# A change to a kernel

A Trainium2 kernel in raw Bass. Each change is traced through the code before it is run; then its result is given, and at the end why.

## The inputs

From the reference program:

~~~python
D_MODEL = 1024
BATCH = 1
SEQ = 512
DEPTH = 1
CHUNK = 64
Q_BLOCK = 128
NORM_EPS = 1e-5
POOL_WIDTH = D_MODEL // 2
POOL_WINDOWS = (2, 4, 8, 16)
POOL_GROUPS = len(POOL_WINDOWS)
POOL_GROUP_DIM = POOL_WIDTH // POOL_GROUPS
DIFF_HEADS = 4
DIFF_HEAD_DIM = 64
DIFF_V_DIM = 2 * DIFF_HEAD_DIM
DIFF_WIDTH = DIFF_HEADS * DIFF_V_DIM
QK_WIDTH = DIFF_HEADS * 2 * DIFF_HEAD_DIM
MIX_WIDTH = POOL_WIDTH + DIFF_WIDTH
IN_WIDTH = POOL_WIDTH + 2 * QK_WIDTH + DIFF_WIDTH
ROT_DIM = DIFF_HEAD_DIM // 4
ROPE_THETA = 500000.0
MEM_LEN = 256
X_HEADS = 4
X_HEAD_DIM = D_MODEL // X_HEADS
N_EXPERTS = 32
TOP_K = 4
D_EXPERT = D_MODEL
SWIGLU_ALPHA = 1.702
SWIGLU_LIMIT = 7.0
EXPERT_BLOCK = 128
HEAD_DIM = 64
RWKV_HEADS = 12
RWKV_WIDTH = RWKV_HEADS * HEAD_DIM
DECAY_LORA = 64
ICLR_LORA = 64
GATE_LORA = 128
ATTN_GROUPS = ((128, 1), (512, 4), (2048, 16))
HEADS_PER_GROUP = 4
ATTN_HEADS = HEADS_PER_GROUP * len(ATTN_GROUPS)
ATTN_WIDTH = ATTN_HEADS * HEAD_DIM
ATTN_BLOCK = 128
def setup_inputs(seed=0):
    out = dict(first_inputs(seed))
    for name, value in second_inputs(seed + 1).items():
        if name != "x":
            out[name + "_2"] = value
    return out
def setup_inputs(seed=0):
    import zlib
    import numpy as np
    out = dict(_drawn_inputs(seed))
    spreads = {}
    factors = {'lambda_k2': 5.774,
     'xattn_norm_g': 8.0,
     'mem_norm_g': 6.171,
     'b_gu': 32.221,
     'b_down': 35.615,
     'g_post_mix_2': 3.784,
     'w2_2': 8.0,
     'lnx_w_2': 4.282,
     'lnx_b_2': 8.0,
     'g_pre_ffn_2': 2.891,
     'g_post_ffn_2': 3.934,
     'ffn_norm_g': 4.378,
     'b_router': 6.622}
    for name, (base, spread) in spreads.items():
        noise = np.random.default_rng([zlib.crc32(name.encode()), seed]).standard_normal(out[name].shape)
        drawn = base * np.exp(spread * noise) if base else spread * noise
        out[name] = __import__('jax').numpy.asarray(drawn.astype(out[name].dtype))
    for name, factor in factors.items():
        out[name] = (out[name] * factor).astype(out[name].dtype)
    return out
~~~

## The kernel

This version passes the check below. Parts that the changes do not touch are left out, as marked.

~~~python
import math
from contextlib import ExitStack, nullcontext
import concourse.bass as bass
from concourse import mybir
from concourse.alu_op_type import AluOpType as ALU
F32 = mybir.dt.float32
F32R = mybir.dt.float32r
BF16 = mybir.dt.bfloat16
I32 = mybir.dt.int32
U32 = mybir.dt.uint32
ACT = mybir.ActivationFunctionType
AX = mybir.AxisListType
P = 128
D = 1024
KD = D // P
S = 512
NT = S // P
# ... lines 18 to 23 left out
HD = 64
# ... lines 25 to 27 left out
E = 32
TOPK = 4
ROUND = 32
NQ = P // ROUND
NR = 3
CAP = NR * ROUND
QD = D // NQ
# ... lines 35 to 41 left out
NSLOT = 6
# ... lines 43 to 65 left out
RWKV_TILES = [("w", 0), ("g", 0)]
# ... lines 67 to 70 left out
class Ring:
    def __init__(self, nc, ctx, units):
        self.buf = ctx.enter_context(nc.sbuf_tensor("weight_ring", [P, NSLOT, SLOT], F32))
        self.landed = [ctx.enter_context(nc.semaphore(f"weights_landed{i}")) for i in range(NSLOT)]
        self.used = ctx.enter_context(nc.semaphore("weights_used"))
        self.units = units
        self.hold = len(units)
        self.next_load = 0
        self.next_use = 0
        self.elsewhere = 0
    def slot(self, u, src):
        cols = src.shape[-1] * (src.shape[1] if len(src.shape) == 3 else 1)
        dst = self.buf[:, u % NSLOT, 0:cols]
# ... lines 84 to 102 left out
class Machine:
    def __init__(self, nc, ctx, dram, units):
        self.nc, self.dram, self.ctx = nc, dram, ctx
        self.ring = Ring(nc, ctx, units)
        self.psum = ctx.enter_context(nc.psum_tensor("psum", [P, 8, 512], F32))
        self.ps = [self.psum[:, i, :] for i in range(8)]
        self.X = ctx.enter_context(nc.sbuf_tensor("X", [P, NT, D], F32))
        self.cols = ctx.enter_context(nc.sbuf_tensor("cols", [P, NCOLS], F32))
        self.ident = ctx.enter_context(nc.sbuf_tensor("ident", [P, P], F32))
        self.subln = ctx.enter_context(nc.sbuf_tensor("subln_scaled", [P, 1], F32))[:, :]
        self.waited = self.sem("pool_waited")
        self.counts = {}
        self.sems = {}
        self.names = 0
# ... lines 117 to 119 left out
    def sem(self, name):
        return self.ctx.enter_context(self.nc.semaphore(name))
# ... lines 122 to 132 left out
    def row(self, name, part=P):
        o, n = ROWS[name]
        return self.dram["rows"][0:1, o:o + n].to_broadcast([part, n])
class Signal:
    def __init__(self, m, name):
        self.sem, self.base = m.named(name)
        self.m, self.name = m, name
    def at(self, n):
        return self.base + n
    def end(self, n):
        self.m.counts[self.name] = self.base + n
def stage_signals(m, *names):
    return [Signal(m, n) for n in names]
def norm(m, st, src, nt, eps, xn, width=D, row=None, gate=None, dst=None, parts=None, scale=None, shift=None,
         spill=None, out=None, split=None):
    nc, ps = m.nc, m.ps
    tmp = st.enter_context(nc.sbuf_tensor(m.name("norm_stats"), [P, 4, nt], F32))
    squares, mean, root, scaled, turned, loaded, rowed, stored, whole, rounded = stage_signals(
        m, "norm_squares", "norm_mean", "norm_root", "norm_scaled", "norm_turned", "row_loaded",
        "norm_rowed", "norm_stored", "norm_whole", "norm_rounded")
# ... lines 153 to 258 left out
    def __init__(self, m, buffers, ahead=0, widths=None, places=None):
        self.m, self.first, self.widths = m, m.ring.next_use + ahead, widths
        self.places = {} if places is None else places
        self.taken = 0
        self.high, self.low = buffers
        self.rounded, self.ready = stage_signals(m, "weights_rounded", "weights_split")
# ... lines 265 to 271 left out
        before = self.places[i][1] if i in self.places else i - 2
# ... lines 273 to 291 left out
        shape = lambda z: z[:, 0:k * cols].rearrange("p (k n) -> p k n", k=k)
        return tuple(shape(z) for z in self.parts_of(i)[2:4])
# ... lines 294 to 296 left out
    def end(self, n):
        self.rounded.end(n), self.ready.end(n)
# ... lines 299 to 444 left out
    N = DH * NT
    sb = lambda name, shape: st.enter_context(nc.sbuf_tensor(name, shape, F32))
    mask, sc, a, aT = sb("mask_diff", [P, S]), sb("scores", [P, 2, 2, S]), sb("weights", [P, 2, S]), sb("weights_T", [P, 2, S])
    o, sq, stat, small = sb("o", [P, N, P]), sb("o_squares", [P, N, P]), sb("stats", [P, N, 2, 4]), sb("o_stats", [P, 4, N])
# ... lines 449 to 581 left out
    done, freed, fetched, squares, mean, root, scaled, turned, rounded = stage_signals(
        m, "tile_done", "tile_freed", "tokens_loaded", "norm_squares", "norm_mean", "norm_root", "norm_scaled", "norm_turned",
        "norm_rounded")
# ... lines 585 to 660 left out
    done, freed, squares, mean, root, scaled, turned, rounded, parted = stage_signals(
        m, "tile_done", "tile_freed", "norm_squares", "norm_mean", "norm_root", "norm_scaled", "norm_turned", "norm_rounded", "x_parted")
# ... lines 663 to 784 left out
def cross_attention(m, st, q, kT, vm, o, split):
    nc, ps = m.nc, m.ps
    N = XH * NT
    scale = XD ** -0.5
    sb = lambda name, shape: st.enter_context(nc.sbuf_tensor(name, shape, F32))
    p, pT, stat = sb("x_probs", [P, 4, MEM]), sb("x_probs_T", [P, 2, MT, S]), sb("x_stats", [P, N, 4])
# ... lines 791 to 794 left out
    with nc.Block() as block:
# ... lines 796 to 834 left out
        def _(act):
            for i in range(N + 5):
                if i < N:
# ... lines 838 to 840 left out
                    nc.scalar.activation(p[:, i % 4, :], ps[i % 4][:, 0:MEM], ACT.Exp, bias=stat[:, i, 1:2], scale=scale,
                                         accum_out=stat[:, i, 2:3]).then_inc(expd.sem, 1)
# ... lines 843 to 880 left out
class SplitBiases:
    def __init__(self, m, full, bias):
        self.m, self.bias = m, bias
        self.full = full
        self.loaded, self.step = stage_signals(m, "biases_loaded", "small_step")
# ... lines 886 to 889 left out
    def split(self, pool):
        Q, full, bias, loaded, step = self.m.nc.gpsimd, self.full, self.bias, self.loaded, self.step
# ... lines 892 to 931 left out
def experts(m, st, lists, members, late, bias, eye, table, hidden, listing):
    nc, ps, ring = m.nc, m.ps, m.ring
    sb = lambda name, shape, dt=F32: st.enter_context(nc.sbuf_tensor(name, shape, dt))
    x, xT, hT = sb("expert_x", [P, NR, QD]), sb("expert_xT", [P, NR, KD, ROUND]), sb("expert_hT", [P, NR, KD, ROUND])
    g, u, s, y = (sb(n, [P, NR, QD]) for n in ("gate", "up", "sigmoid", "expert_y"))
    more = sb("more_weights", [P, EXTRA, SLOT])
    sel = sb("sel_gu", [96, ROUND], BF16)
# ... lines 939 to 946 stand in the diff
        m, "lists_filled", "tables_loaded", "turned", "av_done", "av_copied", "soft_step", "combined")
    lists_made, = stage_signals(m, "masked")
    index_step, index_ready, x_ready, gu_done, gate_ready, gu_freed, sig_done, gate_scaled, h_step, h_ready, \
        down_done, y_copied, y_stored, sel_ready, onehot, listed = stage_signals(
            m, "pool_done", "index_ready", "x_ready", "gu_done", "gate_ready", "gu_freed", "sigmoid_done", "gate_scaled",
# ... lines 952 to 958 stand in the diff
    N = LOOP * E
    LAST = E - 1
# ... lines 961 to 963 left out
    def landing(n):
        i, before = n % SLOTS, n // SLOTS
        if i < NSLOT:
            return ring.landed[(U0 + i) % NSLOT], 16 * ((U0 + i) // NSLOT + 1 + before)
        return more_landed[i - NSLOT].sem, more_landed[i - NSLOT].at(16 * (1 + before))
    raw = expert_units(m.dram)
    with nc.Block() as block:
        @block.sync
        def _(sp):
            def load(n, src, late=None):
                if late is not None or n >= SLOTS:
                    sp.wait_ge(ring.used, U0 + n - SLOTS + 1 if late is None else late + U0 + n - SLOTS + 1)
                elif n < NSLOT:
                    sp.wait_ge(ring.used, U0 + n - NSLOT + 1)
                src = unit_rows(src)
                sp.dma_start(slot(n).rearrange("p (c n) -> p c n", c=2) if len(src.shape) == 3 else slot(n), src).then_inc(landing(n)[0], 16)
# ... lines 980 to 990 left out
        def _(pool):
# ... lines 992 to 996 left out
            pool.wait_ge(index_ready.sem, index_ready.at(1))
            gather()
            pool.wait_ge(lists_made.sem, lists_made.at(1))
            for t in range(NT):
                for k in range(TOPK):
                    nc.gpsimd.indirect_dma_start(listing, bass.IndirectOffsetOnAxis(ap=late.rows[:, t, k:k + 1], axis=0), late.pairs[:, t, k, :], None,
# ... lines 1003 to 1014 stand in the diff
            def landed(n, e=None):
                sem, count = landing(n)
# ... lines 1017 to 1021 left out
            def gate_up(n0, e, loop=None, half_way=lambda: None):
                for k in range(GUN):
# ... lines 1024 to 1031 left out
                    for j in range(NR):
                        if k == 0:
                            pe.wait_ge(x_ready.sem, e * NR + x_ready.at(j + 1))
# ... lines 1035 to 1041 left out
            def down(n0, e, loop=None):
                for k in range(DNN):
                    w = landed(n0 + k, loop)
                    for r in range(2):
                        for j in range(NR):
                            if k == 0 and r == 0:
                                pe.wait_ge(h_ready.sem, e * NR + h_ready.at(j + 1))
                                if j == 0 and not (isinstance(e, int) and e == 0):
                                    pe.wait_ge(y_copied.sem, e + y_copied.at(0))
# ... lines 1051 to 1056 left out
            def make_list(e):
                pe.wait_ge(onehot.sem, e + onehot.at(1))
                list_rows(nc, ps[6], oc, tok).then_inc(listed.sem, 1)
# ... lines 1060 to 1066 left out
            down(GUN + GUN, LAST - 1, LAST)
            down(N - DNN, LAST)
# ... lines 1069 to 1071 left out
        def _(act):
            def sigmoid(e):
                act.wait_ge(bias_done.sem, e + bias_done.at(1))
# ... lines 1075 to 1095 stand in the diff
            def next_index(n):
                dve.wait_ge(listed.sem, n + listed.at(1))
                V.tensor_reduce(lf[:, :], ps[6][:, 0:2 * NR].rearrange("p (j n) -> p j n", n=2), AX.X, ALU.add).then_inc(index_step.sem, 1)
                dve.wait_ge(index_step.sem, n + index_step.at(1))
                V.tensor_scalar(ix[:, :], lf[:, :], float(NQ), quarter[:, :], ALU.mult, ALU.add).then_inc(index_ready.sem, 1)
            def marks(e):
                mark_ranks(nc, oc, iota, members, e).then_inc(onehot.sem, 1)
            def mark(e):
                V.tensor_scalar(sel[:, :], eye[:, e].to_broadcast([96, ROUND]), 1.0, None, ALU.mult).then_inc(sel_ready.sem, 1)
            def turn_x(e):
                for j in range(NR):
                    dve.wait_ge(gathered[j].sem, e * 16 + gathered[j].at(16))
                    V.transpose(xT[:, j, :, :].rearrange("p k s -> p (k s)"), x[:, j, :]).then_inc(x_ready.sem, 1)
            def leave_banks(e):
                if not (isinstance(e, int) and e == 0):
                    dve.wait_ge(h_ready.sem, e * NR + h_ready.at(0))
# ... lines 1112 to 1114 left out
                V.tensor_tensor(g[:, :, :], gate_up_banks[:, :, 0:QD], share(0), ALU.add).then_inc(gate_step.sem, 1)
                V.tensor_tensor(u[:, :, :], gate_up_banks[:, :, QD:2 * QD], share(1), ALU.add).then_inc(gu_freed.sem, 1)
# ... lines 1117 to 1120 left out
            def swiglu(e):
                dve.wait_ge(sig_done.sem, e + sig_done.at(1))
                V.tensor_tensor(g[:, :, :], g[:, :, :], s[:, :, :], ALU.mult).then_inc(gate_scaled.sem, 1)
                dve.wait_ge(up_step.sem, e + up_step.at(1))
                dve.wait_ge(gate_scaled.sem, e + gate_scaled.at(1))
# ... lines 1126 to 1138 stand in the diff
            next_index(0)
            marks(slice(2, 3))
            late.make(dve, lists_made)
# ... lines 1142 to 1146 left out
            next_index(1)
            leave_banks(1)
            turn_x(2)
# ... lines 1150 to 1156 stand in the diff
                leave_banks(e)
                turn_x(e + 1)
                mark(bass.ds(e + 1, 1))
# ... lines 1160 to 1162 left out
            leave_banks(LAST)
            swiglu(LAST)
            copy_y(LAST - 1)
            turn_h(LAST)
# ... lines 1167 to 1174 stand in the diff
        z.end(16 * (N // SLOTS))
def moe_exit(m, members, bias, eye, flag, dense, gates, slots, table, table_over, hidden, place, x, scale, shift, rr, Z, split):
    nc, ps = m.nc, m.ps
# ... lines 1178 to 1184 stand in the diff
    gT, bd = at(136, "gates_T", [S]), at(138, "b_down", [512])
    rowb, stat = at(124, "norm_row", [D]), at(140, "norm_stats", [NT, 8])
    w, xo, xT, hT, g, u, s = at(92, "w", [SLOT]), at(16, "x", [D]), at(20, "xT", [KD, P]), at(108, "hT", [KD, P]), \
        at(112, "gate", [D]), at(116, "up", [D]), at(120, "sigmoid", [D])
    y, oc, sel, iota = at(8, "y", [D]), at(12, "onehot", [NT, P], BF16), at(13, "sel", [P], BF16), at(13.5, "iota", [P])
    tokf, tok, ix, lf = at(14, "tok_f", [2 * NT]), at(14.25, "tok", [2 * NT], BF16), at(14.5, "index", [1], I32), at(14.75, "list", [1])
# ... lines 1191 to 1196 left out
    loaded, onehot, listed, index_ready, gathered, x_turned, x_ready, w_in, w_out, gu_done, sw, sig, h_turned, hT_ready, \
        y_copied, y_stored, prep = stage_signals(
            m, "tables_loaded", "over_onehot", "over_listed", "over_index", "over_gathered", "over_turned", "over_x_ready",
            "over_w_landed", "over_w_used", "over_gu", "over_swiglu", "over_sigmoid", "over_h_turned", "over_hT",
            "over_y_copied", "over_stored", "over_prepared")
    ordered, = stage_signals(m, "over_ordered")
    added, weighed, squares, mean, root, scaled, turned, whole_made, rounded, over_added, diagonal, summed, cleared, dense_turned, dense_copied, shifted, over_tables = stage_signals(
# ... lines 1204 to 1212 stand in the diff
    y_stored.base += 1
    def when(eng):
        return eng.If(eng.value_load(flag[0:1, 0:1], min_val=0, max_val=1) == 1)
# ... lines 1216 to 1221 stand in the diff
            with when(sp):
                sp.dma_start(iota[:, :], m.const("iota")).then_inc(over_tables.sem, 16)
                sp.dma_start(tokf[:, :], m.const("tok")).then_inc(over_tables.sem, 16)
                for r in range(R1 - R0):
                    with sp.Fori(0, E) as e:
                        i = e + r * E
                        for q in range(nw):
                            sp.wait_ge(w_out.sem, i * nw + w_out.at(q))
                            if q < GUN:
                                src = m.dram["w_gu"][bass.ds(e, 1), q * P:(q + 1) * P, :].rearrange("a p n -> p (a n)")
                                dst = w[:, :]
                            else:
                                o = (q - GUN) * 2 * P
                                src = m.dram["w_down"][bass.ds(e, 1), o:o + 2 * P, :].rearrange("a (c p) n -> p (a c) n", p=P)
                                dst = w[:, :].rearrange("p (c n) -> p c n", c=2)
                            sp.dma_start(dst, src).then_inc(w_in.sem, 16)
                        sp.wait_ge(y_copied.sem, i + 1)
                        sp.dma_start(table_over[bass.ds(e, 1), r * P:(r + 1) * P, :].rearrange("a p n -> p (a n)"),
# ... lines 1240 to 1249 stand in the diff
                with pool.Fori(0, (R1 - R0) * E) as i:
                    pool.wait_ge(index_ready.sem, i + 1)
                    pool.sem_inc(m.waited, 1)
                    nc.gpsimd.indirect_dma_start(xo[:, :], None, hidden, bass.IndirectOffsetOnAxis(ap=ix[:, 0:1], axis=0)
                                                 ).then_inc(gathered.sem, 16)
                pool.wait_ge(y_stored.sem, y_stored.at(16 * E * (R1 - R0)))
# ... lines 1256 to 1262 left out
        def _(pe):
# ... lines 1264 to 1269 left out
            with when(pe):
                with pe.Fori(0, (R1 - R0) * E) as i:
                    pe.wait_ge(onehot.sem, i + 1)
# ... lines 1273 to 1303 left out
                for h in range(2):
                    q = slice(32 * h, 32 * h + 32)
                    T.matmul(ps[4 + 2 * (t % 2) + h][:, :], gT[q, t * P:(t + 1) * P], bd[q, :], start=True, stop=False)
# ... lines 1307 to 1313 stand in the diff
                last.then_inc(summed.sem, 1)
            pe.wait_ge(cleared.sem, cleared.at(1))
            pe.wait_ge(loaded.sem, loaded.at(48))
# ... lines 1317 to 1334 left out
        def _(act):
# ... lines 1336 to 1342 left out
            with when(act):
                with act.Fori(0, (R1 - R0) * E) as i:
                    act.wait_ge(gathered.sem, i * 16 + 16)
                    nc.scalar.copy(by_quarters(g[:, :]), xo[:, :].rearrange("p (q k c) -> p k q c", q=NQ, c=ROUND)).then_inc(ordered.sem, 1)
                    act.wait_ge(x_turned.sem, i + 1)
                    nc.scalar.copy(flat(xT), wide(6)).then_inc(x_ready.sem, 1)
# ... lines 1349 to 1352 left out
                    act.wait_ge(w_out.sem, i * nw + w_out.at(nw))
                    act.wait_ge(y_stored.sem, i * 16 + y_stored.at(0))
                    nc.scalar.copy(y[:, :], wide(4)).then_inc(y_copied.sem, 1)
# ... lines 1356 to 1362 stand in the diff
                for k in range(4):
                    last = nc.scalar.activation(whole[t][:, k * P:(k + 1) * P], ps[b][:, k * P:(k + 1) * P], ACT.Identity,
                                                scale=scale[:, k:k + 1], bias=shift[:, k:k + 1])
                last.then_inc(whole_made.sem, 1)
            def high_parts(t):
                for h in range(2):
                    made = (whole_made, shifted)[h]
                    act.wait_ge(made.sem, made.at(t + 1))
                    nc.scalar.copy(x_high[:, 4 * h:4 * h + 4, t * P:(t + 1) * P],
                                   whole[t][:, 512 * h:512 * h + 512].rearrange("p (k s) -> p k s", k=4)).then_inc(rounded.sem, 1)
# ... lines 1373 to 1390 left out
        def _(dve):
            V = nc.vector
            with when(dve):
# ... lines 1394 to 1397 left out
                for r in range(R1 - R0):
                    with dve.Fori(0, E) as e:
# ... lines 1400 to 1403 left out
                        dve.wait_ge(listed.sem, i + 1)
                        V.tensor_reduce(lf[:, :], ps[6][:, 0:2], AX.X, ALU.add).then_inc(prep.sem, 1)
                        dve.wait_ge(prep.sem, i * 2 + (prep.at(2) + 2) + r)
                        V.tensor_copy(ix[:, :], lf[:, :]).then_inc(index_ready.sem, 1)
# ... lines 1408 to 1416 left out
                    V.tensor_scalar(iota[:, :], iota[:, :], float(P), None, ALU.add).then_inc(prep.sem, 1)
                    dve.wait_ge(prep.sem, r * (2 * E + 1) + prep.at(2) + 2 * E + 1)
                for i in range(N):
                    t, k = i // TOPK, i % TOPK
# ... lines 1421 to 1423 left out
                    V.scalar_tensor_tensor(m.X[:, t, :], over[i % 4][:, :], gates[:, 1, t, k:k + 1], m.X[:, t, :],
                                           ALU.mult, ALU.add).then_inc(over_added.sem, 1)
                dve.wait_ge(over_added.sem, over_added.at(N))
            V.memset(lf[:, :], 0.0).then_inc(cleared.sem, 1)
# ... lines 1428 to 1435 stand in the diff
                dve.wait_ge(added.sem, added.at(2 * t + 1))
                b = 4 + 2 * (t % 2)
# ... lines 1438 to 1480 left out
class Modulation:
    def __init__(self, m, st, out, half):
        self.m, self.out, self.half = m, out, half
        sb = lambda name, shape: st.enter_context(m.nc.sbuf_tensor(m.name(name), shape, F32))
        self.silu_c, self.row, self.ones = sb("silu_c", [P, KD, 32]), sb("mod_row", [P, 2, UC]), sb("mod_ones", [P, 1])
        self.silu, self.made, self.copied, self.turned, self.step, self.cleared = stage_signals(
            m, "silu_done", "mod_made", "mod_copied", "mod_turned", "mod_step", "mod_cleared")
# ... lines 1488 to 1519 left out
        m, V, h = self.m, self.m.nc.vector, self.half
# ... lines 1521 to 1529 left out
def project_attention(m, st, x, split, qk, v, Z, rr, masks, kept_X):
    nc, ps = m.nc, m.ps
    sb = lambda name, shape, dt=F32: st.enter_context(nc.sbuf_tensor(name, shape, dt))
    rot, cs, sn, t1, t2 = sb("rot2", [P, P]), sb("cos2", [P, S]), sb("sin2", [P, S]), sb("rot2_a", [P, S]), sb("rot2_b", [P, S])
    done, freed, loaded, step, partner, roped = stage_signals(
        m, "tile_done", "tile_freed", "tables_loaded", "rope_step", "partner_used", "rot_done")
# ... lines 1536 to 1615 left out
def dilated_attention(m, st, qk, v, oT, kept, masks, mod, split, room):
    nc, ps = m.nc, m.ps
    N = 2 * NT
    sb = lambda name, shape, dt=F32: st.enter_context(nc.sbuf_tensor(name, shape, dt))
    sc, stat = room[0], sb("dil_stats", [P, N, 3, 2])
# ... lines 1621 to 1623 left out
    scored, masked, maxed, expd, combined, turned, turned_out, made, out_copied, vs, stored = stage_signals(
# ... lines 1625 to 1635 left out
    before = [sum(parts[:i]) for i in range(N + 1)]
# ... lines 1637 to 1755 left out
    sb = lambda name, shape, dt=F32: st.enter_context(nc.sbuf_tensor(name, shape, dt))
# ... lines 1757 to 1759 left out
    sw, cs, before, a, W, Winv, Wprev, t1 = [m.X[:, i // 2, i % 2 * S:(i % 2 + 1) * S] for i in range(8)]
    loaded, done, scaled, low_rank, shifted, tanhed, rated, factored, scanned, parted, squared, rooted, raised, product, \
        summed, totalled, kept, weighed, step, pair_done, even_stored, odd_stored = stage_signals(
            m, "tables_loaded", "tile_done", "tile_freed", "low_rank_done", "shifted", "tanh_done", "rates_done", "rates_scaled",
            "scanned", "x_parted", "kk_squared", "kk_rooted", "decay_raised", "bonus_product", "kk_summed", "bonus_summed",
            "rows_summed", "row_weighed", "rwkv_step", "pair_done", "norm_stored", "rows_stored")
    stored = (even_stored, odd_stored)
    N = len(RWKV_TILES)
    column = lambda i: {"w": 18, "g": 19, "r": 0, "k": RT, "v": 2 * RT}[RWKV_TILES[i][0]] + RWKV_TILES[i][1]
    place = {z: i for i, z in enumerate(RWKV_TILES)}
# ... lines 1770 to 1900 left out
            def step_(ins):
                n[0] += 1
                ins.then_inc(step.sem, 1)
                dve.wait_ge(step.sem, step.at(n[0]))
# ... lines 1905 to 1997 left out
    X, BK, XT = carve(ring, "slots", RT, P), carve(ring, "slots", H12, HD), carve(ring, "slots", H12, HD)
# ... lines 1999 to 2010 left out
    sb = lambda name, shape: st.enter_context(nc.sbuf_tensor(name, shape, F32))
    g2, bonus_in, stat = sb("g2", [P, RW]), sb("bonus", [P, RT, S]), sb("y_stats", [P, 5, H12])
# ... lines 2013 to 2021 left out
    pairs = lambda z, g: z[:, 2 * g:2 * g + 2, :]
# ... lines 2023 to 2031 left out
        table[name] = len(table)
# ... lines 2033 to 2138 left out
                pe.wait_ge(a_freed.sem, a_done("X", t, l, g))
# ... lines 2140 to 2367 left out
            def step_(ins):
                k[0] += 1
                ins.then_inc(step.sem, 1)
                dve.wait_ge(step.sem, step.at(k[0]))
# ... lines 2372 to 2482 left out
    sb = lambda name, shape, dt=F32: st.enter_context(nc.sbuf_tensor(name, shape, dt))
# ... lines 2484 to 2486 left out
    loaded, done, sigmoid, freed, step, rounded, parted = stage_signals(
        m, "tables_loaded", "tile_done", "rates_done", "tile_freed", "rwkv_step", "x_rounded", "x_parted")
# ... lines 2489 to 2601 left out
def ffn_out(m, F, F_parts, split, row, z, sink, stat, out):
    nc, ps = m.nc, m.ps
    F_high, F_low = F_parts
    done, rounded, parted, squares, mean, root, gated, added, stored = stage_signals(
        m, "tile_done", "x_rounded", "x_parted", "norm_squares", "norm_mean", "norm_root", "row_weighed", "norm_rowed", "norm_stored")
    N = KF // 2
    half = lambda h: slice(512 * h, 512 * h + 512)
    with nc.Block() as block:
# ... lines 2610 to 2643 left out
        def _(act):
# ... lines 2645 to 2647 left out
            for t in range(NT):
                for h in range(2):
# ... lines 2650 to 2652 left out
                    nc.scalar.activation(sink[:, h, :], ps[2 * t + h][:, :], ACT.Square, scale=1.0 / 32,
                                         accum_out=stat[:, t, h:h + 1]).then_inc(squares.sem, 1)
# ... lines 2655 to 2686 left out
        for n, (xs, part) in enumerate(parts):
# ... lines 2688 to 2703 left out
class Room:
    def __init__(self, m, st, name, kbytes, base=None):
        self.m, self.base = m, m.nc.sbuf_base if base is None else base
        if st is not None:
            st.enter_context(m.nc.sbuf_tensor(name, [P, kbytes * 256], F32))
    def at(self, kbytes, name, shape, dt=F32):
        return self.m.nc.alloc_sbuf_tensor_at(self.m.name(name), [P] + list(shape), dt, offset=self.base + int(kbytes * 1024))
# ... lines 2711 to 2714 left out
def project_and_norm(m, M, split, weights, kept_X, gate, next_gate, scale, shift, parts, place):
    nc, ps = m.nc, m.ps
    row, whole, xn, sink, stat = place
    high, low = parts
    done, loaded, gate_turned, row_made, squares, mean, root, gated, added, scaled, turned, whole_made, rounded = stage_signals(
        m, "tile_done", "tables_loaded", "mod_turned", "row_loaded", "norm_squares", "norm_mean", "norm_root",
        "row_weighed", "norm_rowed", "norm_scaled", "norm_turned", "norm_whole", "norm_rounded")
# ... lines 2722 to 2725 left out
    with nc.Block() as block:
# ... lines 2727 to 2801 left out
        def _(dve):
# ... lines 2803 to 2826 left out
            for t in range(NT):
# ... lines 2828 to 2834 left out
                for h in range(2):
                    dve.wait_ge(gated.sem, gated.at(2 * t + h + 1))
                    V.tensor_tensor(m.X[:, t, half(h)], m.X[:, t, half(h)], whole[:, half(h)], ALU.add).then_inc(added.sem, 1)
# ... lines 2838 to 2840 left out
            make_parts(NT - 1)
    done.end(4 * NT), loaded.end(16), gate_turned.end(1), row_made.end(1), squares.end(4 * NT), mean.end(4 * NT), root.end(2 * NT)
# ... lines 2843 to 2854 stand in the diff
        n = [0]
        def step_(ins):
            n[0] += 1
            ins.then_inc(self.step.sem, 1)
            dve.wait_ge(self.step.sem, self.step.at(n[0]))
        step_(V.tensor_tensor(self.shares[:, :, :, :], oh[:, :, :, :], gates[:, 0, :, :].unsqueeze(3).to_broadcast([P, NT, TOPK, E]), ALU.mult))
        V.tensor_reduce(self.dense[:, :, :], self.shares[:, :, :, :].rearrange("p t k e -> p t e k"), AX.X, ALU.add)
        V.tensor_tensor(oh[:, :, :, :], oh[:, :, :, :], rank[:, :, :].unsqueeze(2).to_broadcast([P, NT, TOPK, E]), ALU.mult).then_inc(self.step.sem, 1)
        n[0] += 1
        step_(V.tensor_reduce(of[:, :], tot[:, :], AX.X, ALU.max))
        step_(V.tensor_reduce(sf[:, :, :], oh[:, :, :, :], AX.X, ALU.add))
        past, pairs = self.past, self.pairs
# ... lines 2867 to 2887 stand in the diff
def project_and_route(m, o, split, place, top, hidden, listing):
    nc, ps = m.nc, m.ps
    eye, gates, members = top
    xn, hT = [place(4 * i, "xn", [D]) for i in range(2)], [place(8 + 4 * i, "hT", [KD, P]) for i in range(2)]
    row, sink, wr, br = place(16, "row", [D]), place(20, "sink", [2, 512], BF16), place(22, "w_router", [KD, E]), place(23, "b_router", [E])
    lp = [place(23.25 + 0.5 * i, "logit_parts", [P]) for i in range(2)]
    iota, tok, tokf, ix = place(24.25, "iota", [P]), place(24.75, "tok", [2 * NT], BF16), place(24.78125, "tok_f", [2 * NT]), place(24.8125, "index", [NR], I32)
    lf, quarter = place(24.84375, "index_f", [NR]), place(24.875, "quarter", [1])
    two = place(25, "two_onehots", [2, E])
    oc, oh = place(16, "rank_onehot", [NT, NR, P], BF16), place(27, "onehots", [NT, TOPK, E])
    cst, cstf, chosen = place(29, "triangle", [2, P], BF16), place(12, "triangle_f", [2, P]), place(29.5, "chosen", [NT, E], BF16)
    rank, v8, i8, idf = place(29.75, "ranks", [NT, E]), place(30.25, "top8", [NT, 8]), place(30.375, "top8_i", [NT, 8], U32), place(30.5, "top8_f", [NT, 8])
    lg, tot, stat, sm = place(30.625, "logits", [E]), place(30.75, "totals", [E]), place(30.875, "stats", [NT, 5]), place(31, "gate_tmp", [2, NT])
    done, loaded, added, squares, mean, root, scaled, even_stored, odd_stored, turned, copied, logit, parted, step, exps, ranked, scored, onehot, listed = stage_signals(
        m, "tile_done", "tables_loaded", "norm_rowed", "norm_squares", "norm_mean", "norm_root", "norm_scaled", "norm_stored", "rows_stored", "norm_turned",
        "turned_copied", "logits_done", "x_parted", "small_step", "small_exp", "ranked", "scored", "rank_onehot", "listed")
# ... lines 2904 to 2906 left out
    pads = place(26, "list_pads", [E * NR, 2])[0:ROUND, :, :]
    lists_filled, pad_made = stage_signals(m, "lists_filled", "angle_step")
    with nc.Block() as block:
# ... lines 2910 to 2916 stand in the diff
            pool.wait_ge(pad_made.sem, pad_made.at(1))
            pool.dma_start(listing.rearrange("(n i) w -> i n w", i=ROUND), pads[:, :, :]).then_inc(lists_filled.sem, 16)
            pool.wait_ge(lists_filled.sem, lists_filled.at(16))
        @block.sync
        def _(sp):
            sp.dma_start(cstf[:, :, :].rearrange("p a b -> p (a b)"), m.const("before", P)).then_inc(loaded.sem, 16)
            sp.dma_start(iota[:, :], m.const("iota")).then_inc(loaded.sem, 16)
            sp.dma_start(tokf[:, :], m.const("tok")).then_inc(loaded.sem, 16)
            sp.dma_start(row[:, :], m.row("ffn_norm_g")).then_inc(loaded.sem, 16)
            for k in range(KD):
                q = slice(ROUND * (k % 4), ROUND * (k % 4) + ROUND)
                sp.dma_start(wr[q, k // 4:KD:2, :], m.dram["w_router"].rearrange("(q c) (k e) -> k c q e", q=NQ, k=KD)[k]).then_inc(loaded.sem, 16)
# ... lines 2929 to 3027 left out
            def step_(ins):
                n[0] += 1
                ins.then_inc(step.sem, 1)
                dve.wait_ge(step.sem, step.at(n[0]))
# ... lines 3032 to 3101 left out
def first_norm(m, st, xn, parts, scale, split, neglam):
    nc, ps = m.nc, m.ps
    sb = lambda name, shape: st.enter_context(nc.sbuf_tensor(name, shape, F32))
    rows, tmp, stat = sb("lambda_rows", [P, 2, 2, HD]), sb("lambda_tmp", [P, 4]), sb("norm_stats", [P, 4, NT])
    high, low = parts
    loaded, row_loaded, step, exps, squares, mean, root, scaled, turned, rounded, parted, done = stage_signals(
        m, "loaded", "row_loaded", "small_step", "small_exp", "norm_squares", "norm_mean", "norm_root", "norm_scaled", "norm_turned",
        "norm_rounded", "x_parted", "tile_done")
    first = []
    fetched = [Signal(m, f"arrived{t}") for t in range(NT)]
# ... lines 3112 to 3198 left out
def program(nc, dram, upto=99):
    with ExitStack() as ctx:
# ... lines 3201 to 3245 left out
        with ExitStack() as st:
# ... lines 3247 to 3256 left out
            eye, gates, slots = top.at(0, "eye", [E + 1]), top.at(0.25, "gates", [2, NT, TOPK]), top.at(0.375, "slots", [2, NT, TOPK], I32)
            members, flag = top.at(0.5, "members", [NT, E + 2]), top.at(1.0625, "flag", [1], I32)
            hidden = nc.dram_tensor("hidden", (S, D), F32).ap()
            with ExitStack() as st2:
                weights = weight_parts(m, st2)
                third, fourth = ([kv_place.at(16 * i + 8 * j, f"w_co_{part}", [SLOT], F32R) for j, part in enumerate(("high", "low"))]
                                 for i in range(2))
                split = Split(m, weights, places={2: (third, None), 3: (fourth, None)})
                place = Room(m, None, "route_place", 0).at
                with ExitStack() as st3:
                    cross_attention(m, st3, q, kT, vm, x, split)
# ... lines 3268 to 3277 stand in the diff
                experts(m, st2, lists, members, late, bias, eye[0:96, :], table, hidden, listing)
            x = mix_place.pair(0, "mix_hT", KD)
            weights = tuple(mix_place.at(92 + 16 * i, f"w_{n}", [2, SLOT], F32R) for i, n in enumerate(("high", "low")))
            split = Split(m, weights)
            Z, rr = mix_place.at(32, "final_row", [NT, D]), mix_place.at(140.125, "final_scales", [NT, 2])
            moe_exit(m, members, bias, eye[0:96, :], flag[:, :], dense, gates, slots, table, table_over, hidden, mix_place, x, cols2[:, 1, :],
# ... lines 3284 to 3286 left out
        with ExitStack() as st:
# ... lines 3288 to 3322 left out
            place = beyond(88, "gate_row", [D]), beyond(16, "whole", [D]), beyond(20, "xn", [D]), beyond(140, "sink", [2, 512], BF16), \
# ... lines 3324 to 3338 left out
def constants():
# ... lines 3340 to 3355 left out
    for d in (4, 16):
        past = neg((i - j) % d == 0)
# ... lines 3358 to 3382 left out
def layout(inputs):
# ... lines 3384 to 3396 left out
    rows = {"lambdas": lam}
# ... lines 3398 to 3408 left out
def kernel(**inputs):
# ... lines 3410 to 3414 left out
    for name, a in layout(inputs).items():
        arrays[f"in_{name}"] = a
        dram[name] = nc.dram_tensor(f"in_{name}", a.shape, mybir.dt.from_np(a.dtype), kind="ExternalInput").ap()
    dram["out"] = nc.dram_tensor("out", (S, D), F32, kind="ExternalOutput").ap()
# ... lines 3419 to 3421 left out
~~~

## The check

Each version is built for the chip and then run in the instruction-level simulator with its race detector on. The run must end, and the outputs must be finite and agree with the reference within bounds. A version can fail by a data race, a semaphore race, a deadlock, NaN or inf, wrong values, a read of memory that it has not written, or a refusal by the build. The simulator fills memory that was never written with NaN and refuses most reads of bytes that still belong to an earlier tile. The race detector takes semaphore waits and drains, with what follows from them, as order. Queue order serves between TensorE's matmuls and transposes, except in the row-tile case below; on another engine it does not order a compute instruction's write after an earlier compute instruction's read, whatever the distance. It also counts as data races, when nothing orders them, two engines on one PSUM bank and 32-partition quadrant, reads included; two matmuls from different row tiles of one tiling mode into one bank and quadrant; and two Pool instructions in which different Q7 cores both read or both write the same 16 partitions, the cores being counted from each operand's start partition. A wait on an engine's compute instruction covers its earlier compute instructions. Most reads of SBUF or PSUM bytes last written under another tensor's name are refused, padding included.

## Change 1, to the kernel above

~~~diff
--- before.py
+++ after.py
@@ -939,8 +939,10 @@
     ix, oc, iota, tok, lf, quarter, _ = lists
     held, rows_at = sb("list_held", [P, E * NR, 2]), sb("list_index", [P, E * NR], I32)
     shares = sb("bias_rows", [P, 512])
+    rows_to = sb("table_index", [P, E * NR], I32)
     part = lambda q: slice(ROUND * q, ROUND * q + ROUND)
     hidden = hidden.rearrange("s (q c) -> (s q) c", q=NQ)
+    table_rows = table.rearrange("s (q c) -> (s q) c", q=NQ)
     gate_up_banks = m.psum[:, 0:NR, :]
     y_banks = m.psum[:, NR:2 * NR, 0:QD]
     scattered, lists_held, lists_ready, bias_done, bias_copied, gate_step, up_step = stage_signals(
@@ -952,7 +954,6 @@
             "pooled", "h_ready", "down_done", "y_copied", "y_stored", "sel_gu_ready", "rank_onehot", "listed")
     gathered = [Signal(m, f"fetched{j}") for j in range(NR)]
     more_landed = [Signal(m, f"arrived{i}") for i in range(EXTRA)]
-    y_stored.base += 1
     U0 = ring.next_use
     SLOTS = NSLOT + EXTRA
     LOOP = GUN + DNN
@@ -1003,12 +1004,26 @@
                                                  bounds_check=E * CAP - 1, oob_is_err=False).then_inc(scattered.sem, 16)
             pool.wait_ge(index_ready.sem, index_ready.at(2))
             gather()
+            for t in range(NT):
+                for k in range(TOPK):
+                    nc.gpsimd.indirect_dma_start(table, bass.IndirectOffsetOnAxis(ap=late.left[:, t, k:k + 1], axis=0), late.zeros[:, :], None,
+                                                 bounds_check=S * TOPK - 1, oob_is_err=False).then_inc(scattered.sem, 16)
+            def y_out(e):
+                pool.wait_ge(y_copied.sem, y_copied.at(e + 1))
+                for j in range(NR):
+                    nc.gpsimd.indirect_dma_start(table_rows, bass.IndirectOffsetOnAxis(ap=rows_to[:, NR * e + j:NR * e + j + 1], axis=0), y[:, j, :], None,
+                                                 bounds_check=S * TOPK * NQ - 1, oob_is_err=False).then_inc(y_stored.sem, 16)
             pool.wait_ge(lists_ready.sem, lists_ready.at(1))
             for e in range(3, E):
                 pool.wait_ge(x_ready.sem, x_ready.at(NR * e))
                 for j in range(NR):
                     nc.gpsimd.indirect_dma_start(x[:, j, :], None, hidden, bass.IndirectOffsetOnAxis(ap=rows_at[:, NR * e + j:NR * e + j + 1], axis=0),
                                                  bounds_check=NQ * S - 1, oob_is_err=False).then_inc(gathered[j].sem, 16)
+                y_out(e - 3)
+            for e in range(E - 3, E):
+                y_out(e)
+            pool.wait_ge(scattered.sem, scattered.at(32 * NT * TOPK))
+            pool.wait_ge(y_stored.sem, y_stored.at(16 * NR * E))
         @block.tensor
         def _(pe):
             T = nc.tensor
@@ -1075,21 +1090,12 @@
                 nc.scalar.copy(shares[:, :], ps[7][:, :]).then_inc(bias_copied.sem, 1)
                 act.wait_ge(gate_ready.sem, e + gate_ready.at(1))
                 nc.scalar.activation(s[:, :, :], g[:, :, :], ACT.Sigmoid, scale=1.702).then_inc(sig_done.sem, 1)
-            def y_out(n, e):
-                act.wait_ge(y_copied.sem, n + y_copied.at(1))
-                for q in range(NQ):
-                    dst = table[e, :, q * QD:(q + 1) * QD]
-                    dst = dst.rearrange("a (j p) n -> p (a j) n", p=ROUND) if len(dst.shape) == 3 else dst.rearrange("(j p) n -> p j n", p=ROUND)
-                    act.dma_start(dst, y[part(q), :, :]).then_inc(y_stored.sem, 16)
             sigmoid(0)
             act.wait_ge(scattered.sem, scattered.at(16 * NT * TOPK))
             for q in range(NQ):
                 act.dma_start(held[part(q), :, :], listing.rearrange("(n i) w -> i n w", i=ROUND)).then_inc(lists_held.sem, 16)
             with act.Fori(1, E) as e:
                 sigmoid(e)
-                y_out(e - 1, bass.ds(e - 1, 1))
-            y_out(LAST, LAST)
-            act.wait_ge(y_stored.sem, y_stored.at(64 * E))
         @block.vector
         def _(dve):
             V = nc.vector
@@ -1126,13 +1132,13 @@
                 V.scalar_tensor_tensor(u[:, :, :], u[:, :, :], 1.0, g[:, :, :], ALU.add, ALU.mult).then_inc(h_step.sem, 1)
             def copy_y(e):
                 dve.wait_ge(down_done.sem, e + down_done.at(1))
-                dve.wait_ge(y_stored.sem, e * 64 + y_stored.at(0))
+                if not (isinstance(e, int) and e == 0):
+                    dve.wait_ge(y_stored.sem, e * (16 * NR) + y_stored.at(0))
                 V.tensor_copy(y[:, :, :], y_banks[:, :, :]).then_inc(y_copied.sem, 1)
             def turn_h(e):
                 dve.wait_ge(h_step.sem, e + h_step.at(1))
                 for j in range(NR):
                     V.transpose(hT[:, j, :, :].rearrange("p k s -> p (k s)"), u[:, j, :]).then_inc(h_ready.sem, 1)
-            dve.sem_inc(y_stored.sem, 1)
             mark(slice(0, 1))
             marks(slice(1, 2))
             turn_x(0)
@@ -1150,7 +1156,8 @@
             mark(slice(2, 3))
             swiglu(1)
             dve.wait_ge(lists_held.sem, lists_held.at(16 * NQ))
-            V.tensor_scalar(rows_at[:, :], held[:, :, 0], quarter[:, :], None, ALU.add).then_inc(lists_ready.sem, 1)
+            V.tensor_scalar(rows_at[:, :], held[:, :, 0], quarter[:, :], None, ALU.add)
+            V.tensor_scalar(rows_to[:, :], held[:, :, 1], quarter[:, :], None, ALU.add).then_inc(lists_ready.sem, 1)
             copy_y(0)
             turn_h(1)
             with dve.Fori(2, LAST) as e:
@@ -1167,8 +1174,8 @@
             copy_y(LAST)
     for z in (gu_done, gate_ready, gu_freed, sig_done, gate_scaled, h_step, down_done, y_copied, sel_ready, bias_done, bias_copied, gate_step, up_step):
         z.end(E)
-    onehot.end(2), scattered.end(16 * NT * TOPK), lists_held.end(16 * NQ), lists_ready.end(1), lists_made.end(1)
-    index_step.end(2), index_ready.end(2), listed.end(2), x_ready.end(NR * E), h_ready.end(NR * E), y_stored.end(64 * E)
+    onehot.end(2), scattered.end(32 * NT * TOPK), lists_held.end(16 * NQ), lists_ready.end(1), lists_made.end(1)
+    index_step.end(2), index_ready.end(2), listed.end(2), x_ready.end(NR * E), h_ready.end(NR * E), y_stored.end(16 * NR * E)
     for z in gathered:
         z.end(16 * E)
     for z in more_landed:
@@ -1178,7 +1185,8 @@
     R0, R1 = 0, math.ceil((S - CAP) / P)
     N = NT * TOPK
     at = lambda kb, name, shape, dt=F32: place.at(kb, f"exit_{name}", shape, dt)
-    fetched = [at(32 + 4 * i if i < 15 else 128 + 4 * (i - 15), "fetched", [D]) for i in range(17)]
+    pairs = [at(32 + 8 * i if i < 7 else 128, "rows_pair", [2, D]) for i in range(8)]
+    fetched = [z[:, i, :] for z in pairs for i in range(2)] + [at(88, "whole", [D])[:, :]]
     turner = [at(116 + 0.5 * t, "scaled_ident", [P]) for t in range(NT)]
     whole = [fetched[4 * t + 1 if t else 16] for t in range(NT)]
     sinks = [[fetched[4 * t + i if t else 2 + i] for i in range(2)] for t in range(NT)]
@@ -1204,9 +1212,9 @@
         m, "experts_added", "row_weighed", "norm_squares", "norm_mean", "norm_root", "norm_scaled", "norm_turned",
         "norm_whole", "norm_rounded", "over_added", "gate_diagonal", "rows_summed", "over_cleared", "turned",
         "turned_copied", "shifted", "over_tables")
-    landed = [Signal(m, f"fetched{i}") for i in range(N)]
+    landed = [Signal(m, f"pair_landed{i}") for i in range(8)]
     over_landed = [Signal(m, f"fetched_over{i}") for i in range(4)]
-    rows, rows_over = (z.rearrange("e s d -> (e s) d") for z in (table, table_over))
+    rows, rows_over = table.rearrange("(t p b k) d -> t b p k d", p=P, b=2, k=2), table_over.rearrange("e s d -> (e s) d")
     nw = GUN + DNN
     SW = 4
     w_out.base += 1
@@ -1216,6 +1224,8 @@
     with nc.Block() as block:
         @block.sync
         def _(sp):
+            for i in range(8):
+                sp.dma_start(pairs[i][:, :, :], rows[i // 2, i % 2]).then_inc(landed[i].sem, 16)
             m.ring.load(sp, 0)
             for h in range(2):
                 sp.dma_start(bd[32 * h:32 * h + 32, :], m.dram["b_down"][:, 512 * h:512 * h + 512]).then_inc(loaded.sem, 16)
@@ -1240,10 +1250,6 @@
                                      y[:, :]).then_inc(y_stored.sem, 16)
         @block.gpsimd
         def _(pool):
-            for i in range(N):
-                nc.gpsimd.indirect_dma_start(fetched[i][:, :], None, rows,
-                                             bass.IndirectOffsetOnAxis(ap=slots[:, 0, i // TOPK, i % TOPK:i % TOPK + 1], axis=0)
-                                             ).then_inc(landed[i].sem, 16)
             pool.sem_inc(w_out.sem, 1)
             pool.sem_inc(y_stored.sem, 1)
             with when(pool):
@@ -1307,7 +1313,7 @@
             def gated_rows(t):
                 pe.wait_ge(diagonal.sem, diagonal.at(t + 1))
                 for k in range(1, TOPK):
-                    pe.wait_ge(landed[TOPK * t + k].sem, landed[TOPK * t + k].at(16))
+                    pe.wait_ge(landed[2 * t + k // 2].sem, landed[2 * t + k // 2].at(16))
                     for h in range(2):
                         last = T.matmul(ps[4 + 2 * (t % 2) + h][:, :], diag[TOPK * t + k][:, :],
                                         fetched[TOPK * t + k][:, 512 * h:512 * h + 512], start=False, stop=(k == TOPK - 1))
@@ -1356,7 +1362,7 @@
             nc.scalar.activation(stat[:, 0, 6:7], m.ident[:, 0:1], ACT.Sqrt)
             split.round(act, 0)
             def square(src, t, i):
-                nc.scalar.activation(sinks[t][i][:, :], src, ACT.Square, scale=1.0 / 32, accum_out=stat[:, t, i:i + 1]).then_inc(squares.sem, 1)
+                nc.scalar.activation(sinks[t][i], src, ACT.Square, scale=1.0 / 32, accum_out=stat[:, t, i:i + 1]).then_inc(squares.sem, 1)
             def shift_half(t):
                 b = 2 * (t % 2)
                 act.wait_ge(turned.sem, turned.at(2 * t + 1))
@@ -1428,8 +1434,8 @@
             split.rest(dve, 0)
             dve.wait_ge(loaded.sem, loaded.at(48))
             def add_first(t):
-                dve.wait_ge(landed[TOPK * t].sem, landed[TOPK * t].at(16))
-                V.scalar_tensor_tensor(m.X[:, t, :], fetched[TOPK * t][:, :], gates[:, 0, t, 0:1], m.X[:, t, :],
+                dve.wait_ge(landed[2 * t].sem, landed[2 * t].at(16))
+                V.scalar_tensor_tensor(m.X[:, t, :], fetched[TOPK * t], gates[:, 0, t, 0:1], m.X[:, t, :],
                                        ALU.mult, ALU.add).then_inc(added.sem, 1)
             def add_rows(t):
                 dve.wait_ge(summed.sem, summed.at(t + 1))
@@ -2843,12 +2849,13 @@
     gated.end(2 * NT), added.end(2 * NT), scaled.end(2 * NT), turned.end(2 * NT), whole_made.end(2 * NT), rounded.end(2 * NT)
     return ahead
 class Slots:
-    def __init__(self, m, place, tokf, idf, oh, rank, tot, gates, slots, flag, dense):
+    def __init__(self, m, place, tokf, iota, idf, oh, rank, tot, gates, slots, flag, dense):
         self.m, self.tables, self.dense = m, (idf, oh, rank, tot, gates, slots, flag), dense
         self.shares = place(10, "gate_shares", [NT, TOPK, E])
         self.sf, self.so, self.of = place(0, "slots_f", [NT, TOPK]), place(0.125, "slots_pair", [2, NT, TOPK]), place(0.375, "over", [1])
         self.tokf, self.pairs, self.rows, self.past = tokf, place(0.5, "list_pairs", [NT, TOPK, 2]), place(0.75, "list_rows", [NT, TOPK], I32), \
             place(0.875, "list_past", [2, NT, TOPK])
+        self.zeros, self.left, self.iota = place(4, "table_zeros", [D]), place(1, "table_left", [NT, TOPK], I32), iota
         self.step, = stage_signals(m, "small_step")
     def make(self, dve, made):
         V, (idf, oh, rank, tot, gates, slots, flag), sf, so, of = self.m.nc.vector, self.tables, self.sf, self.so, self.of
@@ -2867,21 +2874,25 @@
         tokens = self.tokf[:, :].rearrange("p (t n) -> p t n", n=2)
         step_(V.tensor_reduce(past[:, 0, :, 0:1].rearrange("p t k -> p (t k)"), tokens, AX.X, ALU.add))
         V.tensor_scalar(pairs[:, :, :, 0], past[:, 0, :, 0:1].to_broadcast([P, NT, TOPK]), float(NQ), None, ALU.mult).then_inc(self.step.sem, 1)
-        V.tensor_copy(pairs[:, :, :, 1], gates[:, 0, :, :]).then_inc(self.step.sem, 1)
+        V.memset(self.zeros[:, :], 0.0).then_inc(self.step.sem, 1)
         V.tensor_scalar(past[:, 1, :, :], sf[:, :, :], float(CAP), float(2 * E * CAP), ALU.is_ge, ALU.mult).then_inc(self.step.sem, 1)
         n[0] += 3
         dve.wait_ge(self.step.sem, self.step.at(n[0]))
+        step_(V.tensor_scalar(pairs[:, :, :, 1], pairs[:, :, :, 0], float(TOPK), float(-NQ), ALU.mult, ALU.add))
+        step_(V.scalar_tensor_tensor(pairs[:, :, :, 1], self.iota[:, 0:TOPK].unsqueeze(1).to_broadcast([P, NT, TOPK]), float(NQ), pairs[:, :, :, 1], ALU.mult, ALU.add))
+        V.tensor_scalar(self.shares[:, 0, :, 0:NT].rearrange("p k t -> p t k"), pairs[:, :, :, 1], 1.0 / NQ, float(S * TOPK), ALU.mult, ALU.add).then_inc(self.step.sem, 1)
+        n[0] += 1
+        dve.wait_ge(self.step.sem, self.step.at(n[0]))
+        step_(V.scalar_tensor_tensor(self.left[:, :, :], past[:, 1, :, :], -float(S * TOPK) / (2 * E * CAP), self.shares[:, 0, :, 0:NT].rearrange("p k t -> p t k"), ALU.mult, ALU.add))
         step_(V.scalar_tensor_tensor(past[:, 0, :, :], idf[:, :, 0:TOPK], float(CAP), sf[:, :, :], ALU.mult, ALU.add))
         V.tensor_tensor(self.rows[:, :, :], past[:, 0, :, :], past[:, 1, :, :], ALU.add).then_inc(made.sem, 1)
         V.tensor_scalar(flag, of[:, :], float(CAP), None, ALU.is_gt).then_inc(self.step.sem, 1)
-        V.tensor_scalar(so[:, 0, :, :], sf[:, :, :], float(CAP - 1), None, ALU.min).then_inc(self.step.sem, 1)
-        n[0] += 2
+        n[0] += 1
         step_(V.tensor_scalar(so[:, 1, :, :], sf[:, :, :], -float(CAP), 0.0, ALU.add, ALU.max))
-        V.scalar_tensor_tensor(so[:, 0, :, :], idf[:, :, 0:TOPK], float(CAP), so[:, 0, :, :], ALU.mult, ALU.add).then_inc(self.step.sem, 1)
         V.scalar_tensor_tensor(so[:, 1, :, :], idf[:, :, 0:TOPK], float(S), so[:, 1, :, :], ALU.mult, ALU.add).then_inc(self.step.sem, 1)
-        n[0] += 2
+        n[0] += 1
         step_(V.scalar_tensor_tensor(gates[:, 1, :, :], sf[:, :, :], float(CAP), gates[:, 0, :, :], ALU.is_ge, ALU.mult))
-        V.tensor_copy(slots[:, :, :, :], so[:, :, :, :]).then_inc(self.step.sem, 1)
+        V.tensor_copy(slots[:, 1, :, :], so[:, 1, :, :]).then_inc(self.step.sem, 1)
         n[0] += 1
         step_(V.tensor_tensor(gates[:, 0, :, :], gates[:, 0, :, :], gates[:, 1, :, :], ALU.subtract))
         self.step.end(n[0])
@@ -2910,7 +2921,7 @@
         @block.gpsimd
         def _(pool):
             Q = nc.gpsimd
-            Q.memset(pads[:, :, 1], 0.0)
+            Q.memset(pads[:, :, 1], float(2 * S * TOPK * NQ))
             pool.wait_ge(loaded.sem, loaded.at(LOADS))
             Q.tensor_scalar(pads[:, :, 0], tokf[0:ROUND, 0:1].to_broadcast([ROUND, E * NR]), float(NQ), float(NQ * S), ALU.mult, ALU.add
                             ).then_inc(pad_made.sem, 1)
@@ -3268,10 +3279,10 @@
                 listing = nc.dram_tensor("expert_lists", (E * CAP, 2), F32).ap()
                 lists, ranked = project_and_route(m, x, split, place, (eye, gates, members), hidden, listing)
                 dense = place(8, "dense_gates", [NT, E])
-                late = Slots(m, place, lists[-1], *ranked, gates, slots, flag[:, :], dense)
+                late = Slots(m, place, lists[-1], lists[2], *ranked, gates, slots, flag[:, :], dense)
         if upto < 4: return finish(m)
         mem_room.close()
-        table = nc.dram_tensor("expert_table", (E, CAP, D), F32).ap()
+        table = nc.dram_tensor("expert_table", (S * TOPK, D), F32).ap()
         table_over = nc.dram_tensor("expert_table_over", (E, S, D), F32).ap()
         with ExitStack() as st:
             with ExitStack() as st2:
~~~

### Trace

1. Hunks in order.
 - `rows_to` is a new SBUF tensor, [128, 96] I32, 384 bytes per partition. `table_rows` views `table` as 8192 rows of 256 floats. The `y_stored` bias is dropped.
 - Pool gains 16 indirect zero scatters into `table` that increment `scattered`. It also gains `y_out(e)` with three indirect stores per expert, and two closing waits.
 - ACT loses its `y_out`; `copy_y` now waits on multiples of 48. DVE also makes `rows_to`. The `end` counts move to 512 and 1536.
 - `moe_exit` uses eight pair tiles, plain SP loads and `pair_landed` signals.
 - `Slots` gains `zeros` (place 4 KiB), `left` (place 1 KiB) and `iota`, and `pairs[...,1]` becomes a destination row. The pad constant becomes 16384. The table becomes (2048, 1024).

2. Destination numbers. `pairs[...,0]` is 4·token. The next lines give 16·token − 4 + 4·`iota[:,0:4]`. This equals 4·(4·token + k) only if `iota` begins at 1, and its constant is left out. With `quarter` = q, `rows_to` is 4·(4·token+k)+q, which is row (4·token+k), quarter q of `table_rows`. A pad gives 16384+q, above the bound 8191, and is dropped under `oob_is_err=False`. Largest real value: 4·2047+3 = 8191, in bounds.

3. Dropped pairs. The scratch `shares[:,0,:,0:NT]` holds 4·token+k+2048. `past[:,1]` is 0 or 2·32·96 = 6144, and the factor is −2048/6144. A dropped pair gets 4·token+k. A kept one gets at least 2048, past the bound 2047. The product with −1/3 rounds to −2048 in fp32, since an ulp there is about 0.0002. Every row of `table` thus gets either a zero row or an expert row, and the two sets are disjoint.

4. Does `late.make` write everything before Pool reads it? `zeros` is memset with a step increment and waited through `n[0] += 3`. `left` is closed by its `step_`. `self.rows` then raises `made`, and Pool waits `lists_made.at(1)` before either scatter. The step counts: three increments after the past/pairs lines, two `step_`, one explicit, two `step_`, then flag plus `step_`; each increment has its `n`. Scratch `shares` is last read by the dense reduction, which later completed waits cover.

5. Overlaps in the place area: `past` is 0.875 to 1.0, `left` 1.0 to 1.0625, `zeros` 4 to 8, dense at 8, `shares` 10 to 12. None meet. `zeros` lies on the old `xn[1]`, used in an earlier block, and is freshly written under its own name. The experts' total cannot be formed because EXTRA and the bases are left out.

6. Deadlock through Pool's static loop? Trip e=3: the gather waits `x_ready` 9, met by `turn_x(2)` before the DVE loop. `y_out(0)` then waits `y_copied` 1, met by `copy_y(0)`, also before the loop. DVE trip 2 runs `turn_x(3)` on that gather and `copy_y(1)` waits `y_stored` 48, raised by `y_out(0)`. Middle trip e=15: `copy_y(14)` needs 672 = 14·48, so `y_out(13)`, which Pool issues after gather 16; that gather needs `x_ready` 48, i.e. `turn_x(15)`, done in trip 14. End: the Pool loop issues up to `y_out(28)` and the tail gives 29, 30, 31. No cycle. `copy_y(0)` needs no wait because nothing has read `y` yet.

7. Is `y_stored` ever met by mixed increments? `y_out(e)` needs `y_copied` e+1, and that copy waited for 48·e. Only one expert's three stores are in flight, and the wait asks for all of them. Sound.

8. Now `scattered`. Pool issues sixteen listing scatters, each with `.then_inc(scattered.sem, 16)`, for 256. Then it does `pool.wait_ge(index_ready.sem, index_ready.at(2))`, `gather()`, and sixteen zero scatters, also `.then_inc(scattered.sem, 16)`, for up to 512. ACT still has `act.wait_ge(scattered.sem, scattered.at(16 * NT * TOPK))`, i.e. 256, before it loads `held` from `listing`. Formerly 256 was the whole total, so the wait could pass only with every listing scatter landed. Does anything hold the zero scatters back until then?

9. `index_ready` 2 comes from `next_index(1)` on DVE, which depends on `listed` and DVE work, not on `scattered`. `gather()` has its body in left-out lines; as called it fills `x` and raises `gathered`. Pool's only printed wait on `scattered` is the closing `scattered.at(32 * NT * TOPK)`. So listing and zero scatters can be in flight together. The Trainium skill's DMA page says that for a Pool DMA each of 16 SDMA engines posts its own +1, that DMAs on one queue are not ordered in completion, and that two in-flight DMAs sharing a semaphore let a wait pass early. Example: fifteen listing scatters complete give 240, the sixteenth has 15 of 16 engines in (255), and one engine's +1 from the first zero scatter makes 256.

10. What follows: ACT's `held` loads may read `listing` rows still being scattered. The wait at 256 can be met by either set of increments, a semaphore race, with a DRAM read/write race behind it. Strong-ordered increments help within one SDMA engine only, so they do not close it.

11. Index production: `rows_at` and `rows_to` are consecutive DVE instructions; the second raises `lists_ready`, and a wait on it covers the first. Both read `held` after `lists_held` reaches 64. Operands are SBUF on DVE, legal.

12. `moe_exit`: pair i covers t=i//2, b=i%2, and the view's row is 4·(128t+p)+2b+k, matching slots 4t+2b and 4t+2b+1. PE waits `landed[2t + k//2]`: k=1 waits pair 2t, k=2 and 3 wait 2t+1. Addresses: pairs 0 to 6 fill 32 to 88, pair 7 fills 128 to 136, `whole` is 88 to 92, and `w` starts at 92. Disjoint. SP reads `table` after Pool's closing waits of 512 and 1536 ended the prior block. `slots[:,0]` is no longer written; its printed reader is gone too.

13. Weighing: arithmetic, loop order and exit tiles hold on the printed lines. The open fault is the partial wait on `scattered` at 256 with 512 now reachable. It stands at the wait itself, ahead of the data race it permits. The forecast is a semaphore race report; the remaining doubt is whether the hidden `gather()` body adds an ordering wait.

Verdict before the run: it fails with a semaphore race (chance of passing: 13 in 100).

### Result

The version failed with a semaphore race.

~~~text
SemaphoreRace: Activation (I-5706) waits for semaphore $163 lists_filled >= 272, which can be met by Pool (I-4049) (incremented it to 32), Pool (I-4052) (incremented it to 48), Pool (I-4055) (incremented it to 64), Pool (I-4058) (incremented it to 80), Pool (I-4061) (incremented it to 96), Pool (I-4064) (incremented it to 112), Pool (I-4067) (incremented it to 128), Pool (I-4070) (incremented it to 144), Pool (I-4073) (incremented it to 160), Pool (I-4076) (incremented it to 176), Pool (I-4079) (incremented it to 192), Pool (I-4082) (incremented it to 208), Pool (I-4085) (incremented it to 224), Pool (I-4088) (incremented it to 240), Pool (I-4091) (incremented it to 256), Pool (I-4094) (incremented it to 272) and also by Pool (I-4107) (incremented it to 288), Pool (I-4110) (incremented it to 304), Pool (I-4113) (incremented it to 320), Pool (I-4116) (incremented it to 336), Pool (I-4119)
~~~

## Trying a fix

Steps 8 to 10 found it. lists_filled >= 272 is Activation's wait for 256 above base 16; I-4049 to I-4094 are the listing scatters, I-4107 onward the zero scatters. The message is cut. Repair: Pool must await 256 before the first zero scatter.

~~~diff
--- before.py
+++ after.py
@@ -1005,4 +1005,5 @@
             pool.wait_ge(index_ready.sem, index_ready.at(2))
             gather()
+            pool.wait_ge(scattered.sem, scattered.at(16 * NT * TOPK))
             for t in range(NT):
                 for k in range(TOPK):
~~~

Every zero scatter now follows the sixteen increments that Activation counts, so none can stand in for them. The new wait needs only listing scatters already issued, so it adds no cycle; totals stay 512 and no space is used. Doubt remains over faults the first one hid: the first value of `iota`, the place of `zeros`, and left-out uses of the regrouped `fetched` tiles. Chance of passing: 80 in 100.

The patched version passed the check.

The passing run confirms the unordered increments of the shared semaphore as the fault; nothing was run on a chip. The patch cures it but adds more order than needed, giving up the overlap of the listing and zero scatters. The repair line's "Pool must await 256" is too strong: a separate semaphore for the zero scatters, with its own closing wait and `end` count, would also serve. `iota`, `zeros` and `fetched` raised no further fault.

## Why change 1 failed

An increment that a wait does not count, and that can stand in for one it counts, is safe only when ordered after that wait or after the increments it counts; the zero scatters had neither order. The check applies this rule, and the Trainium skill's DMA page gives the ground: each of these Pool DMAs posts sixteen separate +1s. By that page a chip could read stale list rows too (not run). Before the change, listing scatters alone raised `scattered` in this block.

The trace in hindsight. Steps 8 and 9 decided it: a partial wait, and no printed Pool wait on `scattered` between the two groups. Step 8's 256 and 512 are counts above the base.

Step 9 left open the body of `gather()`; the result settles that it adds no saving wait. Step 2's condition that `iota` begins at 1, and step 6's loop order, partly in left-out lines, are borne out by the patched version, which keeps both. The data race named in step 10 was not reported separately; the patched version shows none, since its partial wait can be met only by listing scatters.

To carry over. When a change adds DMA increments to a semaphore already in use, look for every wait that does not count them and check that they are ordered after that wait or after the increments it counts; otherwise, for example, add such an order or use a separate semaphore. Raising the last wait and the `end` count does not protect a wait in the middle on another engine.
